# A change to a kernel

A Trainium2 kernel in raw Bass. Each change is traced through the code before it is run; then its result is given, and at the end why.

## The inputs

From the reference program:

~~~python
D_MODEL = 1024
BATCH = 1
SEQ = 256
DEPTH = 2
HEAD_DIM = 64
NUM_BUCKETS = 32
MAX_DISTANCE = 128
N_BIAS_HEADS = 16
A_HEADS = 8
A_KV = 2
A_WINDOW = 128
B_HEADS = 8
B_KV = 2
CMP_BLOCK = 32
CMP_STRIDE = 16
CMP_HIDDEN = 256
SLC_BLOCK = 64
SLC_TOPN = 16
B_WINDOW = 512
C_HEADS = 16
IDX_HEADS = 8
IDX_DIM = 32
C_TOPK_MAX = 256
D_FF = 2816
N_EXPERTS = 8
TOP_K = 2
Q_BLOCK = 128
SLC_Q_CHUNK = 64
ALPHA = (2.0 * DEPTH) ** 0.25
BETA = (8.0 * DEPTH) ** -0.25
LN_EPS = 1e-5
NEG = -1e30
POS_BIG = 1e30
A_Q = A_HEADS * HEAD_DIM
A_KVW = A_KV * HEAD_DIM
B_Q = B_HEADS * HEAD_DIM
B_KVW = B_KV * HEAD_DIM
W_IN0_SIZES = [A_Q, A_KVW, A_KVW, B_Q, 6 * B_KVW, 3 * B_HEADS]
W_IN0_COLS = sum(W_IN0_SIZES)
W_IN1_SIZES = [C_HEADS * HEAD_DIM, HEAD_DIM, HEAD_DIM, IDX_HEADS * IDX_DIM, IDX_DIM, IDX_HEADS]
W_IN1_COLS = sum(W_IN1_SIZES)
CMP_IN = CMP_BLOCK * HEAD_DIM
kernel_name = 'hybrid_swa_nsa_dsa_deepnorm'
f32 = jnp.float32
~~~

The reference program's inputs, by name, type and shape:

~~~text
x: float32 [1, 256, 1024]
rel_bias: float32 [32, 16]
l0_w_in: float32 [1024, 2072]
l0_sinks: float32 [8]
l0_cmpk_pos: float32 [32, 64]
l0_cmpk_w1: float32 [2048, 256]
l0_cmpk_w2: float32 [256, 64]
l0_cmpv_pos: float32 [32, 64]
l0_cmpv_w1: float32 [2048, 256]
l0_cmpv_w2: float32 [256, 64]
l0_w_out: float32 [1024, 1024]
l0_ln1_g: float32 [1024]
l0_ln1_b: float32 [1024]
l0_ffn_gate: float32 [1024, 2816]
l0_ffn_up: float32 [1024, 2816]
l0_ffn_down: float32 [2816, 1024]
l0_ln2_g: float32 [1024]
l0_ln2_b: float32 [1024]
l1_w_in: float32 [1024, 1448]
l1_w_out: float32 [1024, 1024]
l1_ln1_g: float32 [1024]
l1_ln1_b: float32 [1024]
l1_router: float32 [1024, 8]
l1_exp_gate: float32 [8, 1024, 2816]
l1_exp_up: float32 [8, 1024, 2816]
l1_exp_down: float32 [8, 2816, 1024]
l1_ln2_g: float32 [1024]
l1_ln2_b: float32 [1024]
~~~

## The kernel

This version passes the check below. Parts that the changes do not touch are left out, as marked.

~~~python
import math
from contextlib import ExitStack
import numpy as np
import concourse.bass as bass
from concourse import mybir
F32 = mybir.dt.float32
F32R = mybir.dt.float32r
I32 = mybir.dt.int32
ALU = mybir.AluOpType
ACT = mybir.ActivationFunctionType
AX = mybir.AxisListType
P = 128
S = 256
# ... lines 14 to 16 left out
DH = 64
# ... lines 18 to 24 left out
N_CMP = 15
CMP_HID = 256
CMP_PAIRS = 16
# ... lines 28 to 30 left out
SCALE = DH ** -0.5
# ... lines 32 to 39 left out
W_FLOATS = 16576
# ... lines 41 to 46 left out
C_ID, C_FLIP, C_UP, C_IOTA, C_TRI, C_ROW, C_BD = 0, 128, 256, 384, 640, 704, 705
C_COLS = 713
VEC = 384
# ... lines 50 to 57 left out
def chunks_before(slots, block, q, size=NC):
    same = [n for n in range(size) if slots[n] == slots[q]]
    at = same.index(q)
    return size * block + same[at - 1] + 1 if at else size * (block - 1) + same[-1] + 1
def build(nc, t, out, scratch):
    with ExitStack() as ctx:
        def sb(name, shape, dt=F32):
            return ctx.enter_context(nc.sbuf_tensor(name, shape, dt))
        starts = {}
        def area(name, shape):
            made = sb(name, shape)
# ... lines 69 to 74 left out
        W = area("W", [P, W_FLOATS])
# ... lines 76 to 80 left out
        qbuf = sb("qbuf", [P, 8, S])
        kvbuf = sb("kvbuf", [P, 3, S])
        cst = sb("cst", [P, C_COLS])
        ident = cst[:, C_ID:C_ID + P]
        flip = cst[:, C_FLIP:C_FLIP + P]
        upper = cst[:, C_UP:C_UP + P]
        iota = cst[:, C_IOTA:C_IOTA + S]
# ... lines 88 to 99 stand in the diff
        bnst = small[:, 104:128].rearrange("p (a b c) -> p a b c", a=2, b=2)
        mv = small[:, 128:132].rearrange("p (a b) -> p a b", b=2)
        rstd = small[:, 132:134]
        wi = sb("wi", [P, TT, 8])
        overflow = sb("overflow", [P, 1], I32)
        route = sb("route", [P, 64])
        comb = route[:, 0:16].rearrange("p (a b) -> p a b", b=8)
        mask = route[:, 16:32].rearrange("p (a b) -> p a b", b=8)
        rank = route[:, 32:48].rearrange("p (a b) -> p a b", b=8)
        cmp_m = route[:, 0:16]
        cmp_s = route[:, 16:32]
        cmp_c = route[:, 32:48]
        ps = [ctx.enter_context(nc.psum_tensor(f"ps{i}", [P, HALF], F32)) for i in range(8)]
# ... lines 113 to 120 stand in the diff
        w1k = gu[2][:, :].rearrange("p (i n) -> p i n", i=CMP_PAIRS)
        w1v = gu[3][:, :].rearrange("p (i n) -> p i n", i=CMP_PAIRS)
        g1 = gu[1]
        onehot = g1[0:NB, 0:VEC]
        negvec = g1[0:16, VEC:2 * VEC]
        rvec = g1[0:16, 2 * VEC:3 * VEC]
        posrow = g1[0:16, 1152:1408]
# ... lines 128 to 133 stand in the diff
        w2k = g1[:, 2176:2432].rearrange("p (f d) -> p f d", f=2)
        w2v = g1[:, 3728:3856].rearrange("p (f d) -> p f d", f=2)
        hidv = g1[:, 3856:4096].rearrange("p (f n) -> p f n", f=2)
        w_cmp = [d[:, :].rearrange("p (k c) -> p k c", c=4 * P) for d in dn[0:2]]
        gel = g1[:, 2432:3152].rearrange("p (a n) -> p a n", n=120)
        kcbd = g1[:, 3152:3182]
# ... lines 140 to 145 left out
        blk = dn[3][:, 1024:1984].rearrange("p (v i n) -> p v i n", v=2, i=CMP_PAIRS)
# ... lines 147 to 150 left out
        hh = W[:, 14912:15424].rearrange("p (b f) -> p b f", b=2)
# ... lines 152 to 154 left out
        moe_up_hi = [part(f"moe_up_hi{i}", over, first, DN)
                     for i, (over, first) in enumerate((("W", 0), ("W", DN), ("x", 0), ("xT", 0)))]
        dn_hi = [part("ffn_dn_hi", "gu3", 0, 2 * DN), part("moe_dn_hi", "W", GU, 2 * DN)]
        xTh = part("xT_hi", "xT", 0, KD * S)[:, :].rearrange("p (k s) -> p k s", k=KD)
        xTl = part("xT_lo", "W", KD * W1_COLS, KD * S)[:, :].rearrange("p (k s) -> p k s", k=KD)
        hTh = part("hT_hi", "W", 15424, 512)[:, :].rearrange("p (b s q) -> p b s q", b=2, s=2)
        hTl = part("hT_lo", "W", 15936, 512)[:, :].rearrange("p (b s q) -> p b s q", b=2, s=2)
        w_in1 = W[:, 0:KD * W1_COLS].rearrange("p (k c) -> p k c", c=W1_COLS)
# ... lines 163 to 171 left out
        y = W[:, 8192:10240].rearrange("p (a d) -> p a d", a=2)
        xh = part("x_hi", "T8", 0, 2 * D)[:, :].rearrange("p (a d) -> p a d", a=2)
        xl = part("x_lo", "T8", 2 * D, 2 * D)[:, :].rearrange("p (a d) -> p a d", a=2)
        xgh = part("xg_hi", "W", 10240, D)[:, :].rearrange("p (k q) -> p k q", k=KD)
        xgl = part("xg_lo", "W", 11264, D)[:, :].rearrange("p (k q) -> p k q", k=KD)
        yeh = part("ye_hi", "W", 12288, D)
        yel = part("ye_lo", "W", 13312, D)
        pick = part("pick", "W", 14336, 2 * P)[:, :].rearrange("p (a q) -> p a q", a=2)
        pickT = part("pickT", "W", 14592, 2 * P)[:, :].rearrange("p (a q) -> p a q", a=2)
        rt = W[:, 10240:11264].rearrange("p (b n) -> p b n", b=4)
        wr = W[:, 12288:12352].rearrange("p (k e) -> p k e", e=8)
        ones = W[:, 12352:12480]
        ld_x, ld_cst, ld_vec, ld_pos, ld_w2, ld_w1, ld_flat = [sem(n) for n in (
            "ld_x", "ld_cst", "ld_vec", "ld_pos", "ld_w2", "ld_w1", "ld_flat")]
# ... lines 186 to 192 left out
        t8a_made, vec_step = sem("t8a_made"), sem("vec_step")
        blk_made, cmp_pe, cmp_v, cmp_a = sem("blk_made"), sem("cmp_pe"), sem("cmp_v"), sem("cmp_a")
        gates_exp, gates_made = sem("gates_exp"), sem("gates_made")
        at = [{n: sem(f"at{layer}_{n}") for n in (
            "scores", "biased", "negmax", "sink_arg", "exp", "sink_exp", "pt", "pt_v", "pt_a", "o", "o_out")} for layer in range(2)]
# ... lines 198 to 218 left out
        front += [("dup", kv, g, 2 * kv + g, 2) for kv in range(2) for g in range(2)]
# ... lines 220 to 225 left out
            return n // 2
        units0 = [(kind, qt, g) for kind in "ASW" for qt in range(2) for g in range(2)]
        units1 = [("C", qt, c) for qt in range(2) for c in range(4)]
        def heads_of(u):
            kind, qt, g = u
# ... lines 231 to 237 stand in the diff
        def ffn_dn_part(c):
            return 3 * c + 3
        def moe_parts(e):
            return FFN_PARTS + 7 + 3 * NC * e
        def moe_up_part(e, q, h):
# ... lines 243 to 255 left out
        def _(sp):
# ... lines 257 to 259 left out
            for i in range(4):
# ... lines 261 to 267 left out
                if i == 1:
# ... lines 269 to 271 left out
                    src = bass.AP(scratch.tensor, scratch.offset, [[1, P], [VEC, 16], [1, S]])
                    sp.dma_start(flat_T, src).then_inc(ld_flat, 16)
            sp.dma_start(w1k, t["l0_cmpk_w1"].rearrange("(i p) n -> p i n", p=P)).then_inc(ld_w1, 16)
            sp.dma_start(w1v, t["l0_cmpv_w1"].rearrange("(i p) n -> p i n", p=P)).then_inc(ld_w1, 16)
# ... lines 276 to 303 left out
            def expert(e, count, last, start=0):
                for q in range(start, NC):
                    if q + 2 < NC:
                        load_up(e, count, q + 2)
                    elif not last:
# ... lines 309 to 335 left out
        def _(pool):
# ... lines 337 to 342 left out
            for qt in range(TT):
                wk = P * (qt + 1)
                pool.wait_ge(idx_acc, 8 * (qt + 1))
                nc.gpsimd.affine_select(out=score[:, qt, 0:wk], in_=score[:, qt, 0:wk], pattern=[[-1, wk]],
                                        compare_op=ALU.is_ge, fill=NEG, base=P * qt,
                                        channel_multiplier=1).then_inc(idx_causal, 1)
            for i, (_, qt, c) in enumerate(units1):
                wk = P * (qt + 1)
                pool.wait_ge(idx_sel, qt + 1)
                if i >= 2:
                    pool.wait_ge(at[1]["biased"], 4 * (i - 1))
                dst = ts8[:, i % 2, 0:4 * wk].rearrange("p (h k) -> p h k", h=4)
                nc.gpsimd.tensor_tensor(dst, T8[:, 4 * c:4 * c + 4, S - wk:S], rep(sel[:, qt, 0:wk], 4),
                                        ALU.add).then_inc(ts_made, 1)
        def copy_front(eng, copy, j, ready):
# ... lines 358 to 362 left out
            elif kind == "xT":
                copy(xT[:, 2 * job[1]:2 * job[1] + 2, :], bank[:, :].rearrange("p (k s) -> p k s", k=2))\
                    .then_inc(ready, 1)
            elif kind == "colsA":
                copy(job[1][:, job[2], :], bank[:, 0:S]).then_inc(ready, 1)
            elif kind == "cols":
                copy(job[1], bank[:, 0:S]).then_inc(ready, 1)
            elif kind == "dup":
# ... lines 371 to 373 left out
            elif kind == "v":
# ... lines 375 to 379 left out
            elif kind == "flip":
                copy(T8[:, 2 * job[1]:2 * job[1] + 2, :], bank[:, :].rearrange("p (h k) -> p h k", h=2))\
                    .then_inc(ready, 1)
        def copy_p1(eng, copy, j, ready):
# ... lines 384 to 387 left out
            elif job[0] == "k":
                copy(kT1, bank[:, 0:S]).then_inc(ready, 1)
            elif job[0] == "qi":
                copy(qiT[:, job[1], :], bank[:, 0:S]).then_inc(ready, 1)
            elif job[0] == "ki":
                copy(kiT, bank[:, 0:S]).then_inc(ready, 1)
            else:
                copy(v1[:, job[1], :], bank[:, 0:DH])
                copy(wi[:, job[1], :], bank[:, DH:DH + 8]).then_inc(ready, 1)
# ... lines 397 to 405 stand in the diff
                return nc.scalar.copy(dst, src)
            act.dma_start(relb, t["rel_bias"]).then_inc(ld_vec, 16)
            act.dma_start(onehot, t["vecs"][:, 0:VEC]).then_inc(ld_vec, 16)
            act.dma_start(negvec, t["vecs"][0:16, VEC:2 * VEC]).then_inc(ld_vec, 16)
            act.dma_start(posrow[:, 0:P], t["l0_cmpk_pos"].rearrange("(i j) d -> i (j d)", j=2)).then_inc(ld_pos, 16)
# ... lines 411 to 418 left out
            act.dma_start(w_out, t["l0_w_out"].rearrange("(k p) c -> p k c", p=P)).then_inc(ld_wout, 16)
            act.wait_ge(front_v, v_jobs(NF))
            act.wait_ge(front_a, a_jobs(NF))
            nc.scalar.activation(gates, gates, ACT.Exp, scale=-1.0).then_inc(gates_exp, 1)
            def exps(a, units, i):
# ... lines 424 to 439 stand in the diff
                if i >= 2:
# ... lines 441 to 456 stand in the diff
                act.wait_ge(lnx[i]["var"], 1)
                nc.scalar.activation(rstd, rstd, ACT.Sqrt).then_inc(lnx[i]["sd"], 1)
            def ln_params(i, g, b):
                act.dma_start(lnp[:, 0, :], to_all(t[g], D)).then_inc(ld_lnp, 16)
                act.dma_start(lnp[:, 1, :], to_all(t[b], D)).then_inc(ld_lnp, 16)
# ... lines 462 to 516 left out
            for qt in range(TT):
                wk = P * (qt + 1)
                for i in range(4):
                    n = 4 * qt + i
                    act.wait_ge(idx_pe, qt + 1)
                    if n >= 2:
# ... lines 523 to 533 stand in the diff
                copy_tr(act, copy, 3, j, tr[3]["a"])
            act.wait_ge(outp[1], 4)
            act.dma_start(wr, t["l1_router"].rearrange("(k p) e -> p k e", p=P)).then_inc(ld_wr, 16)
            layer_norm_sd(2)
            for j in (1, 3):
                copy_tr(act, copy, 4, j, tr[4]["a"])
            act.wait_ge(lnx[2]["x"], TT)
            ln_params(3, "l1_ln2_g", "l1_ln2_b")
            for tt in range(TT):
                act.wait_ge(logits_v, tt + 1)
                nc.scalar.activation(comb[:, tt, :], comb[:, tt, :], ACT.Exp,
                                     bias=rank[:, tt, 0:1]).then_inc(route_exp, 1)
# ... lines 546 to 629 left out
        def _(dve):
            steps = [0]
            def link(ins):
                steps[0] += 1
                ins.then_inc(vec_step, 1)
                dve.wait_ge(vec_step, steps[0])
            def copy(dst, src):
                return nc.vector.tensor_copy(dst, src)
            v = nc.vector
            link(v.memset(kcbd, 0.0))
            link(v.memset(csc, INV_SCALE * NEG))
            dve.wait_ge(front_pe, 1)
            dve.wait_ge(ld_vec, 48)
            v.scalar_tensor_tensor(out=rvec, in0=ps[0][0:16, 0:VEC], scalar=INV_SCALE, in1=negvec,
                                   op0=ALU.mult, op1=ALU.add).then_inc(front_v, 1)
# ... lines 645 to 648 left out
            for kv in range(2):
                for half in range(2):
                    src = kt2[:, kv].rearrange("p g (n i two) -> p i g n two", i=8, two=2)
                    src = src[:, :, :, half:half + N_CMP, 0]
                    dst = blk[:, kv, 8 * half:8 * half + 8, :].rearrange("p i (g n) -> p i g n", g=2)
                    pos = rep_last(pos2[:, kv, 8 * half:8 * half + 8], N_CMP)
                    for g in range(2):
                        v.tensor_tensor(dst[:, :, g, :], src[:, :, g, :], pos, ALU.add)\
                            .then_inc(blk_made, 1)
            dve.wait_ge(gates_exp, 1)
            link(v.tensor_scalar(gates, gates, 1.0, None, ALU.add))
            v.reciprocal(gates, gates).then_inc(gates_made, 1)
            def bias_scores(a, units, i):
                u = units[i]
                kind, qt, g = u
                wk = P * (qt + 1)
# ... lines 665 to 670 stand in the diff
                    if i == 0:
                        dve.wait_ge(ld_w2, 48)
                if kind == "C":
                    dve.wait_ge(ts_made, i + 1)
                for s, h in enumerate(heads_of(u)):
                    if kind == "A":
                        bias = T8a[:, h, :] if qt else T8[:, h, P:S]
                    elif kind == "C":
                        bias = ts8[:, i % 2, (h - 4 * g) * wk:(h - 4 * g + 1) * wk]
                    else:
# ... lines 681 to 687 stand in the diff
                v.tensor_scalar(neg[:, i % 2, :], mx[:, i % 2, :], -1.0, None, ALU.mult).then_inc(a["negmax"], 1)
                if kind == "A":
                    dve.wait_ge(a["negmax"], i + 1)
                    if i >= 2:
                        dve.wait_ge(a["sink_exp"], i - 1)
                    v.tensor_tensor(sk[:, i % 2, :], sinks[:, 4 * g:4 * g + 4], neg[:, i % 2, :], ALU.add)\
                        .then_inc(a["sink_arg"], 1)
            def pt_copy(a, units, i):
                nk = units[i][1] + 1
                dve.wait_ge(a["pt"], i + 1)
                if i >= 2:
                    dve.wait_ge(a["o"], i - 1)
                src = ps[4][:, :].rearrange("p (h k q) -> p h k q", h=2, k=2)[:, :, 0:nk, :]
                copy(pT[:, i % 2, 0:2, 0:nk, :], src).then_inc(a["pt_v"], 1)
            def mix_out(a, units, i):
                kind, qt, g = units[i]
                dve.wait_ge(a["exp"], 4 * (i + 1))
# ... lines 705 to 714 stand in the diff
                    link(v.tensor_tensor(cf, cf, gates[:, qt, br:br + 4], ALU.mult))
                dve.wait_ge(a["o"], i + 1)
                src = ps[6][:, 0:S].rearrange("p (h d) -> p h d", h=4)
                cfb = rep_last(cf, DH)
                if kind == "C":
                    dst = mix[:, qt, S * g:S * (g + 1)].rearrange("p (r f d) -> p f r d", r=2, f=2)
                    v.tensor_tensor(dst, src.rearrange("p (f r) d -> p f r d", f=2),
                                    cfb.rearrange("p (f r) d -> p f r d", f=2), ALU.mult).then_inc(a["o_out"], 1)
                    return
                base = (0 if kind == "A" else HALF) + S * g
                dst = mix[:, qt, base:base + S].rearrange("p (h d) -> p h d", h=4)
                if kind == "W":
                    tmp = otmp.rearrange("p (h d) -> p h d", h=4)
                    v.tensor_tensor(tmp, src, cfb, ALU.mult).then_inc(a["o_out"], 1)
                    dve.wait_ge(a["o_out"], i + 1)
                    link(v.tensor_tensor(dst, dst, tmp, ALU.add))
                else:
                    v.tensor_tensor(dst, src, cfb, ALU.mult).then_inc(a["o_out"], 1)
            cn = [0]
            def cstep(ins):
                cn[0] += 1
                ins.then_inc(cmp_v, 1)
                dve.wait_ge(cmp_v, cn[0])
# ... lines 738 to 748 stand in the diff
                    cstep(v.tensor_tensor(gel[:, 5, :], gel[:, 4, :], gel[:, 0, :], ALU.mult))
                    src = gel[:, 5, 60:120].rearrange("p (f n) -> p f n", f=2)
# ... lines 751 to 764 stand in the diff
                    bias = T8[:, 8:16, :].rearrange("p (g j) k -> p j g k", g=2)
                    cstep(v.tensor_tensor(sc[:, 0, :, :, 0:7], src[:, 0, :, :, 0:7],
                                          bias[:, :, :, P + first::16], ALU.add))
                    cstep(v.tensor_tensor(sc[:, 1], src[:, 1], bias[:, :, :, first::16], ALU.add))
# ... lines 769 to 775 stand in the diff
                    cstep(v.reciprocal(cmp_c, cmp_s))
                    gate = gates[:, :, 0:8].rearrange("p a (g j) -> p a j g", g=2)
                    c4 = cmp_c.rearrange("p (a j g) -> p a j g", a=2, j=4)
# ... lines 779 to 804 stand in the diff
                for tt in range(TT):
                    for half in range(2):
                        n = 2 * tt + half
                        dve.wait_ge(sems, need(n))
                        dst = x[:, tt, half * HALF:(half + 1) * HALF]
                        link(v.scalar_tensor_tensor(out=dst, in0=dst, scalar=ALPHA, in1=ps[banks + n][:, :],
                                                    op0=ALU.mult, op1=ALU.add))
            def layer_norm(i, z):
                for tt in range(TT):
                    for half in range(2):
                        link(v.bn_stats(bnst[:, tt, half, :], z[:, tt, half * HALF:(half + 1) * HALF]))
                    link(v.bn_aggr(mv[:, tt, :], bnst[:, tt, :, :]))
                v.tensor_scalar(rstd, mv[:, :, 1], EPS, None, ALU.add).then_inc(lnx[i]["var"], 1)
                dve.wait_ge(lnx[i]["sd"], 1)
                link(v.reciprocal(rstd, rstd))
                dve.wait_ge(ld_lnp, 32 * (i + 1))
                for tt in range(TT):
                    link(v.tensor_scalar(z[:, tt, :], z[:, tt, :], mv[:, tt, 0:1], rstd[:, tt:tt + 1],
                                         ALU.subtract, ALU.mult))
                    link(v.tensor_tensor(z[:, tt, :], z[:, tt, :], lnp[:, 0, :], ALU.mult))
                    v.tensor_tensor(z[:, tt, :], z[:, tt, :], lnp[:, 1, :], ALU.add).then_inc(lnx[i]["x"], 1)
# ... lines 826 to 829 left out
            def low(dst, src, hi):
                return v.tensor_tensor(dst, src, hi.bitcast(F32), ALU.subtract)
# ... lines 832 to 875 left out
            for qt in range(TT):
                wk = P * (qt + 1)
                sc = score[:, qt, 0:wk]
                for i in range(4):
                    n = 4 * qt + i
                    dve.wait_ge(idx_relu, n + 1)
                    for r in range(2):
                        h = i + 4 * r
                        src, w = relu[:, n % 2, r, 0:wk], wi[:, qt, h:h + 1]
                        if i == 0 and r == 0:
                            ins = v.tensor_scalar(sc, src, w, None, ALU.mult)
                        else:
                            ins = v.scalar_tensor_tensor(out=sc, in0=src, scalar=w, in1=sc, op0=ALU.mult,
                                                         op1=ALU.add)
                        ins.then_inc(idx_acc, 1)
                        dve.wait_ge(idx_acc, 2 * n + r + 1)
            for qt in range(TT):
                wk = P * (qt + 1)
                sc = score[:, qt, 0:wk]
                dve.wait_ge(idx_causal, qt + 1)
                for _ in range(TOPK // 8):
                    link(v.max(m8, sc))
# ... lines 898 to 910 stand in the diff
            out_add(2, outp[1], lambda n: n + 1)
            layer_norm(2, x)
            for j in (0, 2):
                copy_tr(dve, copy, 4, j, tr[4]["v"])
            dve.wait_ge(outp[1], 4)
# ... lines 916 to 922 left out
            link(copy(mask, ps[4][:, 0:16].rearrange("p (a e) -> p a e", a=2)))
            for tt in range(TT):
# ... lines 925 to 928 left out
                link(v.tensor_tensor(r8, other, own, ALU.is_gt))
                link(v.tensor_tensor(e8, other, own, ALU.is_equal))
                link(v.tensor_tensor(e8, e8, tri8, ALU.mult))
                link(v.tensor_tensor(r8, r8, e8, ALU.add))
                link(v.tensor_reduce(rank[:, tt, 0:1], lg, AX.X, ALU.max))
                link(v.tensor_scalar(rank[:, tt, 0:1], rank[:, tt, 0:1], -1.0, None, ALU.mult))
                copy(comb[:, tt, :], lg).then_inc(logits_v, 1)
                dve.wait_ge(route_exp, tt + 1)
                link(v.tensor_reduce(rank[:, tt, :], r8, AX.X, ALU.add))
                link(v.tensor_scalar(mask[:, tt, :], rank[:, tt, :], 1.5, None, ALU.is_lt))
                link(v.tensor_tensor(comb[:, tt, :], comb[:, tt, :], mask[:, tt, :], ALU.mult))
                s1 = rt[:, 2 * tt, 64:65]
                link(v.tensor_reduce(s1, comb[:, tt, :], AX.X, ALU.add))
                link(v.reciprocal(s1, s1))
# ... lines 943 to 945 left out
            link(copy(rank, ps[5][:, 0:16].rearrange("p (a e) -> p a e", a=2)))
            cnt = rt[:, 0, 66:67]
            link(v.tensor_reduce(cnt, ps[5][:, 16:24], AX.X, ALU.max))
# ... lines 949 to 978 left out
            def add_scattered(e, ex):
                col = slice(ex, ex + 1) if isinstance(ex, int) else bass.ds(ex, 1)
                for n, bank in enumerate((6, 7, 4, 5)):
# ... lines 982 to 984 left out
                    v.scalar_tensor_tensor(out=dst, in0=ps[bank][:, :], scalar=comb[:, tt, col], in1=dst,
                                           op0=ALU.mult, op1=ALU.add).then_inc(y_added, 1)
# ... lines 987 to 1039 left out
        def _(pe):
            mm = nc.tensor.matmul
            def over_k(dst, lhsT, rhs):
                for k in range(KD):
                    last = mm(dst, lhsT(k), rhs(k), start=(k == 0), stop=(k == KD - 1))
                return last
            def transposes(i, src):
                for j in range(4):
                    for kk in range(2):
                        for tt in range(TT):
                            n = 2 * kk + tt
                            last = nc.tensor.transpose(ps[j][:, n * P:(n + 1) * P],
                                                       src[:, tt, (2 * j + kk) * P:(2 * j + kk + 1) * P], ident)
# ... lines 1053 to 1055 left out
            for j, job in enumerate(front):
# ... lines 1057 to 1059 left out
                if kind in ("colsA", "cols", "dup", "v") and "xT" not in seen:
                    seen.add("xT")
# ... lines 1062 to 1064 left out
                if piece is not None and piece not in seen:
                    seen.add(piece)
                    pe.wait_ge(ld_win[piece], 32 if piece == 2 else 16)
                if kind == "rvec":
                    pe.wait_ge(ld_vec, 48)
                    last = mm(bank[0:16, 0:VEC], relb, onehot, start=True, stop=True)
                elif kind == "pos":
                    pe.wait_ge(ld_pos, 32)
                    for n in range(2):
                        last = nc.tensor.transpose(bank[:, 16 * n:16 * n + 16], posrow[:, P * n:P * n + P],
                                                   ident[0:16, 0:16])
                elif kind == "xT":
                    pe.wait_ge(ld_x, 16)
                    for kk in range(2):
                        for tt in range(TT):
                            n = 2 * kk + tt
                            last = nc.tensor.transpose(bank[:, n * P:(n + 1) * P],
                                                       x[:, tt, (2 * job[1] + kk) * P:(2 * job[1] + kk + 1) * P],
                                                       ident)
                elif kind in ("colsA", "cols"):
                    c = job[-2]
                    last = over_k(bank[:, 0:S], lambda k: w_in0[:, k, c:c + P], lambda k: xT[:, k, :])
                elif kind == "dup":
                    c = P * job[3]
                    last = over_k(bank[:, 0:S], lambda k: w_cmp[k // 4][:, k % 4, c:c + P], lambda k: xT[:, k, :])
                elif kind == "v":
# ... lines 1091 to 1094 left out
                elif kind == "flip":
                    pe.wait_ge(ld_flat, 16)
                    last = mm(bank[:, :], flip, flat_T[:, 2 * job[1]:2 * job[1] + 2, :], start=True, stop=True)
# ... lines 1098 to 1100 left out
            def scores(a, units, i):
                kind, qt, g = units[i]
                wk = P * (qt + 1)
# ... lines 1104 to 1106 left out
                for s in order:
                    h = heads_of(units[i])[s]
                    if kind == "C":
                        r = slice(DH * (h % 2), DH * (h % 2) + DH)
                        q, k = qbuf[r, h // 2, qt * P:(qt + 1) * P], kT1[r, 0:wk]
                    else:
                        r = slice(DH * g, DH * g + DH)
                        q = (qaT if kind == "A" else qbT)[r, s, qt * P:(qt + 1) * P]
                        k = {"A": kaT, "S": ksT, "W": kwT}[kind][r, 0:wk]
                    last = mm(ps[2 * (i % 2) + s // 2][:, (s % 2) * S:(s % 2) * S + wk], q, k, start=True, stop=True)
                last.then_inc(a["scores"], 1)
            def turn(a, units, i):
                u = units[i]
                pe.wait_ge(a["exp"], 4 * (i + 1))
                if i >= 1:
                    pe.wait_ge(a["pt_v"], i)
                    pe.wait_ge(a["pt_a"], i)
                for s in range(4):
# ... lines 1125 to 1131 stand in the diff
                pe.wait_ge(a["pt_v"], i + 1)
                pe.wait_ge(a["pt_a"], i + 1)
                if i >= 1:
                    pe.wait_ge(a["o_out"], i)
                for s in range(4):
                    for kt in range(qt + 1):
                        vv = v1[:, kt, :] if kind == "C" else \
                            {"A": va, "S": vs, "W": vw}[kind][:, kt, DH * g:DH * g + DH]
                        last = mm(ps[6][:, s * DH:(s + 1) * DH], pT[:, i % 2, s, kt, :], vv,
# ... lines 1141 to 1156 stand in the diff
                    for f in range(2):
                        mm(ps[7][:, 0:30], w2k[:, f, :], hid[:, 0, f, :], start=(f == 0), stop=(f == 1))
# ... lines 1159 to 1189 stand in the diff
                pe.wait_ge(tr[2 * i + 1]["v"], 2)
                pe.wait_ge(tr[2 * i + 1]["a"], 2)
                pe.wait_ge(ld_wout, 16 * (i + 1))
                for tt in range(TT):
                    for half in range(2):
                        over_k(ps[4 + 2 * tt + half][:, :], lambda k: xT[:, k, tt * P:(tt + 1) * P],
                               lambda k: w_out[:, k, half * HALF:(half + 1) * HALF]).then_inc(outp[i], 1)
            pe.wait_ge(cmp_v, CMP_DONE["mixed1"])
# ... lines 1198 to 1202 left out
            def three(dst, a_hi, a_lo, b_hi, b_lo, start, stop):
                mm(dst, a_hi, b_hi, start=start, stop=False)
                mm(dst, a_hi, b_lo, start=False, stop=False)
                return mm(dst, a_lo, b_hi, start=False, stop=stop)
# ... lines 1207 to 1232 left out
            def ffn_turn(q):
# ... lines 1234 to 1236 left out
                for s in range(2):
                    last = nc.tensor.transpose(ps[3][:, s * P:(s + 1) * P], hh[:, q % 2, s * P:(s + 1) * P], ident)
# ... lines 1239 to 1259 left out
            for j, job in enumerate(proj1):
# ... lines 1261 to 1268 left out
                else:
# ... lines 1270 to 1272 left out
                    elif job[0] == "k":
                        def lhsT(k):
                            return w_in1[:, k, K1:K1 + P]
                    elif job[0] == "qi":
# ... lines 1277 to 1285 left out
            for qt in range(TT):
                wk = P * (qt + 1)
                if qt:
                    pe.wait_ge(idx_relu, 4)
                for h in range(8):
                    r = slice(32 * (h % 4), 32 * (h % 4) + 32)
                    last = mm(ps[h % 4][:, (h // 4) * S:(h // 4) * S + wk], qiT[r, h // 4, qt * P:(qt + 1) * P],
                              kiT[r, 0:wk], start=True, stop=True)
# ... lines 1294 to 1306 stand in the diff
            pe.wait_ge(lnx[2]["x"], TT)
            transposes(4, x)
            pe.wait_ge(tr[4]["v"], 2)
            pe.wait_ge(tr[4]["a"], 2)
            pe.wait_ge(ld_wr, 16)
# ... lines 1312 to 1317 left out
            mm(ps[5][:, 0:8], upper, mask[:, 0, :], start=True, stop=True)
            mm(ps[5][:, 8:16], ones, mask[:, 0, :], start=True, stop=False)
            mm(ps[5][:, 8:16], upper, mask[:, 1, :], start=False, stop=True)
            mm(ps[5][:, 16:24], ones, mask[:, 0, :], start=True, stop=False)
            mm(ps[5][:, 16:24], ones, mask[:, 1, :], start=False, stop=True).then_inc(rank_pe, 1)
# ... lines 1323 to 1326 left out
            def moe_turn(e, q):
                pe.wait_ge(moe_h, NC * e + q + 1)
                wait_for_chunks(pe, moe_hTl, NC * e + q)
                for s in range(2):
                    last = nc.tensor.transpose(ps[2][:, s * P:(s + 1) * P], hh[:, q % NC % 2, s * P:(s + 1) * P],
                                               ident)
# ... lines 1333 to 1339 left out
            def gather(e):
                pe.wait_ge(pick_made, 2 * e + 2)
                for k in range(KD):
                    for tt in range(TT):
                        for src in (xh, xl):
                            last = mm(ps[6 + k // 4][:, (k % 4) * P:(k % 4 + 1) * P],
                                      src[:, tt, k * P:(k + 1) * P], pick[:, tt, :],
                                      start=(tt == 0 and src is xh), stop=(tt == TT - 1 and src is xl))
                last.then_inc(gathered, 1)
            def turn_picks(e):
                for tt in range(TT):
                    last = nc.tensor.transpose(ps[3][:, tt * P:(tt + 1) * P], pick[:, tt, :].bitcast(F32), ident)
                last.then_inc(pickT_pe, 1)
            def scatter(e):
                pe.wait_ge(pickT_a, e + 1)
                for n, bank in enumerate((6, 7, 4, 5)):
# ... lines 1356 to 1359 left out
                    mm(ps[bank][:, :], pickT[:, tt, :], yeh[:, cols], start=True, stop=False)
                    mm(ps[bank][:, :], pickT[:, tt, :], yel[:, cols], start=False, stop=True)\
# ... lines 1362 to 1400 left out
def constants():
# ... lines 1402 to 1409 left out
    c[:, C_BD:C_BD + 8] = (i[:, None] // N_CMP) == np.arange(8)[None, :]
# ... lines 1411 to 1445 left out
def kernel(**inputs):
# ... lines 1447 to 1455 left out
    scratch = nc.dram_tensor("bias_rows", (16, VEC), F32, kind="Internal").ap()
# ... lines 1457 to 1459 left out
~~~

## The check

Each version is built for the chip and then run in the instruction-level simulator with its race detector on. The run must end, and the outputs must be finite and agree with the reference within bounds. A version can fail by a data race, a semaphore race, a deadlock, NaN or inf, wrong values, a read of memory that it has not written, or a refusal by the build. The simulator fills memory that was never written with NaN and refuses most reads of bytes that still belong to an earlier tile.

## Change 1, to the kernel above

~~~diff
--- before.py
+++ after.py
@@ -88,12 +88,12 @@
         tri8 = cst[:, C_TRI:C_TRI + 64].rearrange("p (a b) -> p a b", b=8)
         rowvalid = cst[:, C_ROW:C_ROW + 1]
         bdmask = cst[:, C_BD:C_BD + 8]
-        small = sb("small", [P, 136])
+        small = sb("small", [P, 152])
         mx = small[:, 0:8].rearrange("p (a b) -> p a b", b=4)
         neg = small[:, 8:16].rearrange("p (a b) -> p a b", b=4)
-        sums = small[:, 16:24].rearrange("p (a b) -> p a b", b=4)
-        sk = small[:, 24:32].rearrange("p (a b) -> p a b", b=4)
-        ske = small[:, 32:40].rearrange("p (a b) -> p a b", b=4)
+        sums = small[:, 136:152].rearrange("p (a b) -> p a b", b=4)
+        sk = small[:, 16:24].rearrange("p (a b) -> p a b", b=4)
+        ske = small[:, 24:40].rearrange("p (a b) -> p a b", b=4)
         coef = small[:, 40:48].rearrange("p (a b) -> p a b", b=4)
         gates = small[:, 48:96].rearrange("p (a b) -> p a b", b=24)
         sinks = small[:, 96:104]
@@ -113,8 +113,7 @@
         w_in0 = W[:, 0:KD * W0_COLS].rearrange("p (k c) -> p k c", c=W0_COLS)
         w_out = W[:, 0:KD * D].rearrange("p (k c) -> p k c", c=D)
         o = KD * D
-        s_sb = W[:, o:o + 2048].rearrange("p (b h k) -> p b h k", b=2, h=4)
-        p_sb = W[:, o + 2048:o + 4096].rearrange("p (b n) -> p b n", b=2)
+        s_sb = W[:, o:o + 4096].rearrange("p (b h k) -> p b h k", b=4, h=4)
         pT = W[:, o + 4096:o + 6144].rearrange("p (b h k q) -> p b h k q", b=2, h=4, k=2)
         mix = W[:, o + 6144:o + 8192].rearrange("p (a d) -> p a d", a=2)
         flat_T = gu[0][:, :].rearrange("p (h k) -> p h k", h=16)
@@ -128,6 +127,7 @@
         vcbd = g1[0:120, 0:512]
         cPT = g1[0:120, 512:768].rearrange("p (a q) -> p a q", a=2)
         ctmp = g1[:, 768:1280]
+        hid_rows = ctmp[0:2 * N_CMP, :]
         va = g1[:, 1408:1664].rearrange("p (a d) -> p a d", a=2)
         vs = g1[:, 1664:1920].rearrange("p (a d) -> p a d", a=2)
         vw = g1[:, 1920:2176].rearrange("p (a d) -> p a d", a=2)
@@ -231,7 +231,8 @@
             return [4 * g, 4 * g + 2, 4 * g + 1, 4 * g + 3] if kind == "C" else list(range(4 * g, 4 * g + 4))
         proj1 = [("q", m) for m in range(8)] + [("k",), ("qi", 0), ("qi", 1), ("ki",), ("v", 0), ("v", 1)]
         NP1 = len(proj1)
-        CMP_DONE = {"z": 4, "gelu": 9, "kv": 12, "centred": 16, "coef": 20, "turned": 21, "taken0": 22, "mixed1": 25}
+        CMP_DONE = {"hidden": 1, "z": 5, "gelu": 10, "kv": 13, "centred": 17, "coef": 21, "turned": 22,
+                    "taken0": 23, "mixed1": 26}
         FFN_PARTS = 3 * NC
         def ffn_up_part(c, h):
             return 3 * c + h + 1 if c else h + 1
@@ -397,9 +398,6 @@
         def copy_tr(eng, copy, i, j, ready):
             eng.wait_ge(tr[i]["pe"], j + 1)
             copy(xT[:, 2 * j:2 * j + 2, :], ps[j][:, :].rearrange("p (k s) -> p k s", k=2)).then_inc(ready, 1)
-        def unit_p(u, i):
-            wk = P * (u[1] + 1)
-            return p_sb[:, i % 2, 0:4 * wk].rearrange("p (h k) -> p h k", h=4)
         @block.scalar
         def _(act):
             def copy(dst, src):
@@ -424,16 +422,15 @@
                 u = units[i]
                 wk = P * (u[1] + 1)
                 act.wait_ge(a["negmax"], i + 1)
-                if i >= 2:
-                    act.wait_ge(a["pt"], i - 1)
-                    act.wait_ge(a["o_out"], i - 1)
+                if i >= 4:
+                    act.wait_ge(a["o_out"], i - 3)
                 for h in range(4):
-                    nc.scalar.activation(unit_p(u, i)[:, h, :], s_sb[:, i % 2, h, 0:wk], ACT.Exp,
+                    nc.scalar.activation(s_sb[:, i % 4, h, 0:wk], s_sb[:, i % 4, h, 0:wk], ACT.Exp,
                                          bias=neg[:, i % 2, h:h + 1],
-                                         accum_out=sums[:, i % 2, h:h + 1]).then_inc(a["exp"], 1)
+                                         accum_out=sums[:, i % 4, h:h + 1]).then_inc(a["exp"], 1)
                 if u[0] == "A":
                     act.wait_ge(a["sink_arg"], i + 1)
-                    nc.scalar.activation(ske[:, i % 2, :], sk[:, i % 2, :], ACT.Exp).then_inc(a["sink_exp"], 1)
+                    nc.scalar.activation(ske[:, i % 4, :], sk[:, i % 2, :], ACT.Exp).then_inc(a["sink_exp"], 1)
             def pt_copy(a, units, i):
                 nk = units[i][1] + 1
                 act.wait_ge(a["pt"], i + 1)
@@ -441,16 +438,16 @@
                     act.wait_ge(a["o"], i - 1)
                 src = ps[5][:, :].rearrange("p (h k q) -> p h k q", h=2, k=2)[:, :, 0:nk, :]
                 copy(pT[:, i % 2, 2:4, 0:nk, :], src).then_inc(a["pt_a"], 1)
-            for i in range(len(units0) + 1):
+            for i in range(len(units0) + 2):
                 if i < len(units0):
                     exps(at[0], units0, i)
-                if i >= 1:
-                    pt_copy(at[0], units0, i - 1)
-                if i == 3:
+                if i >= 2:
+                    pt_copy(at[0], units0, i - 2)
+                if i == 4:
                     act.wait_ge(cmp_v, CMP_DONE["z"])
                     nc.scalar.activation(gel[:, 3, :], gel[:, 2, :], ACT.Exp,
                                          scale=-2.0 * math.sqrt(2.0 / math.pi)).then_inc(cmp_a, 1)
-                if i == 7:
+                if i == 8:
                     act.wait_ge(cmp_v, CMP_DONE["centred"])
                     nc.scalar.activation(csc, csc, ACT.Exp, scale=SCALE).then_inc(cmp_a, 1)
             def layer_norm_sd(i):
@@ -523,11 +520,11 @@
                         act.wait_ge(idx_acc, 2 * (n - 1))
                     src = ps[i][:, :].rearrange("p (h k) -> p h k", h=2)[:, :, 0:wk]
                     nc.scalar.activation(relu[:, n % 2, :, 0:wk], src, ACT.Relu).then_inc(idx_relu, 1)
-            for i in range(len(units1) + 1):
+            for i in range(len(units1) + 2):
                 if i < len(units1):
                     exps(at[1], units1, i)
-                if i >= 1:
-                    pt_copy(at[1], units1, i - 1)
+                if i >= 2:
+                    pt_copy(at[1], units1, i - 2)
             act.wait_ge(tr[3]["pe"], 4)
             ln_params(2, "l1_ln1_g", "l1_ln1_b")
             for j in (1, 3):
@@ -665,6 +662,8 @@
                 dve.wait_ge(a["scores"], i + 1)
                 if i >= 2:
                     dve.wait_ge(a["exp"], 4 * (i - 1))
+                if i >= 4:
+                    dve.wait_ge(a["pt"], i - 3)
                 if kind == "A" and i < 4:
                     if qt:
                         dve.wait_ge(t8a_made, 2)
@@ -681,7 +680,7 @@
                         bias = T8[:, 8 + h, S - wk:S]
                     src = ps[2 * (i % 2) + s // 2][:, (s % 2) * S:(s % 2) * S + wk]
                     init = sinks[:, h:h + 1] if kind == "A" else -3e38
-                    v.tensor_tensor_reduce(out=s_sb[:, i % 2, s, 0:wk], in0=src, in1=bias, scale=SCALE, scalar=init,
+                    v.tensor_tensor_reduce(out=s_sb[:, i % 4, s, 0:wk], in0=src, in1=bias, scale=SCALE, scalar=init,
                                            op0=ALU.add, op1=ALU.max, accum_out=mx[:, i % 2, s:s + 1])\
                         .then_inc(a["biased"], 1)
                 dve.wait_ge(a["biased"], 4 * (i + 1))
@@ -705,10 +704,10 @@
                 cf = coef[:, i % 2, :]
                 if kind == "A":
                     dve.wait_ge(a["sink_exp"], i + 1)
-                    link(v.tensor_tensor(cf, sums[:, i % 2, :], ske[:, i % 2, :], ALU.add))
+                    link(v.tensor_tensor(cf, sums[:, i % 4, :], ske[:, i % 4, :], ALU.add))
                     link(v.reciprocal(cf, cf))
                 else:
-                    link(v.reciprocal(cf, sums[:, i % 2, :]))
+                    link(v.reciprocal(cf, sums[:, i % 4, :]))
                 if kind in "SW":
                     dve.wait_ge(gates_made, 1)
                     br = 8 * (1 if kind == "S" else 2) + 4 * g
@@ -738,11 +737,14 @@
             def cmp_step(k):
                 if k == 0:
                     dve.wait_ge(cmp_pe, 1)
+                    cstep(copy(hid_rows, ps[7][0:2 * N_CMP, :]))
+                elif k == 1:
+                    dve.wait_ge(cmp_pe, 2)
                     cstep(copy(gel[:, 0, :], ps[7][:, 0:120]))
                     cstep(v.tensor_tensor(gel[:, 1, :], gel[:, 0, :], gel[:, 0, :], ALU.mult))
                     cstep(v.tensor_scalar(gel[:, 2, :], gel[:, 1, :], 0.044715, 1.0, ALU.mult, ALU.add))
                     cstep(v.tensor_tensor(gel[:, 2, :], gel[:, 2, :], gel[:, 0, :], ALU.mult))
-                elif k == 1:
+                elif k == 2:
                     dve.wait_ge(cmp_a, 1)
                     cstep(v.tensor_scalar(gel[:, 4, :], gel[:, 3, :], 1.0, None, ALU.add))
                     cstep(v.reciprocal(gel[:, 4, :], gel[:, 4, :]))
@@ -751,14 +753,14 @@
                     dst = hidv.rearrange("p f (r n) -> p f r n", r=4)
                     for f in range(2):
                         cstep(copy(dst[:, f], rep(src[:, f, :], 4)))
-                elif k == 2:
-                    dve.wait_ge(cmp_pe, 2)
+                elif k == 3:
+                    dve.wait_ge(cmp_pe, 3)
                     cstep(copy(kcbd[0:DH, 0:N_CMP], ps[7][0:DH, 0:N_CMP]))
                     cstep(copy(kcbd[DH:P, N_CMP:2 * N_CMP], ps[7][DH:P, N_CMP:2 * N_CMP]))
                     cstep(v.tensor_tensor(vcbd.rearrange("p (h d) -> p h d", h=8), rep(ps[7][0:120, DH:2 * DH], 8),
                                           rep_last(bdmask[0:120, :], DH), ALU.mult))
-                elif k == 3:
-                    dve.wait_ge(cmp_pe, 3)
+                elif k == 4:
+                    dve.wait_ge(cmp_pe, 4)
                     sc = csc.rearrange("p (a j g n) -> p a j g n", a=2, j=4, g=2)
                     src = ps[7][:, 0:240].rearrange("p (a j g n) -> p a j g n", a=2, j=4, g=2)
                     first = 2 * 16 - 1
@@ -769,7 +771,7 @@
                     sc3 = csc.rearrange("p (h n) -> p h n", n=N_CMP)
                     cstep(v.tensor_reduce(cmp_m, sc3, AX.X, ALU.max))
                     cstep(v.tensor_tensor(sc3, sc3, rep_last(cmp_m, N_CMP), ALU.subtract))
-                elif k == 4:
+                elif k == 5:
                     dve.wait_ge(cmp_a, 2)
                     sc3 = csc.rearrange("p (h n) -> p h n", n=N_CMP)
                     cstep(v.tensor_reduce(cmp_s, sc3, AX.X, ALU.add))
@@ -779,26 +781,26 @@
                     dve.wait_ge(gates_made, 1)
                     cstep(v.tensor_tensor(c4, c4, gate, ALU.mult))
                     cstep(v.tensor_scalar(cmp_c[:, 0:8], cmp_c[:, 0:8], rowvalid, None, ALU.mult))
-                elif k == 5:
-                    dve.wait_ge(cmp_pe, 4)
+                elif k == 6:
+                    dve.wait_ge(cmp_pe, 5)
                     cstep(copy(cPT, ps[7][0:120, 0:2 * P].rearrange("p (a q) -> p a q", a=2)))
                 else:
-                    qt = k - 6
-                    dve.wait_ge(cmp_pe, 5 + qt)
+                    qt = k - 7
+                    dve.wait_ge(cmp_pe, 6 + qt)
                     cstep(v.tensor_tensor(ctmp.rearrange("p (h d) -> p h d", h=8),
                                           ps[7][:, :].rearrange("p (h d) -> p h d", h=8),
                                           rep_last(cmp_c[:, 8 * qt:8 * qt + 8], DH), ALU.mult))
                     dst = mix[:, qt, HALF:D].rearrange("p (g j d) -> p j g d", g=2, j=4)
                     cstep(v.tensor_tensor(dst, dst, ctmp.rearrange("p (j g d) -> p j g d", j=4, g=2), ALU.add))
-            CMP_AT = {2: 0, 4: 1, 5: 2, 6: 3, 8: 4, 10: 5, 12: 6, 13: 7}
+            CMP_AT = {2: 0, 3: 1, 5: 2, 6: 3, 7: 4, 9: 5, 10: 6, 12: 7, 13: 8}
             n0 = len(units0)
-            for i in range(n0 + 2):
+            for i in range(n0 + 3):
                 if i < n0:
                     bias_scores(at[0], units0, i)
-                if 1 <= i <= n0:
-                    pt_copy(at[0], units0, i - 1)
-                if i >= 2:
-                    mix_out(at[0], units0, i - 2)
+                if 2 <= i <= n0 + 1:
+                    pt_copy(at[0], units0, i - 2)
+                if i >= 3:
+                    mix_out(at[0], units0, i - 3)
                 if i in CMP_AT:
                     cmp_step(CMP_AT[i])
             def out_add(i, sems, need, banks=4):
@@ -898,13 +900,13 @@
                     link(v.match_replace(sc, m8, sc, TAKEN))
                 v.tensor_scalar(sel[:, qt, 0:wk], sc, -2e38, INV_SCALE * NEG, ALU.is_gt, ALU.mult).then_inc(idx_sel, 1)
             n1 = len(units1)
-            for i in range(n1 + 2):
+            for i in range(n1 + 3):
                 if i < n1:
                     bias_scores(at[1], units1, i)
-                if 1 <= i <= n1:
-                    pt_copy(at[1], units1, i - 1)
-                if i >= 2:
-                    mix_out(at[1], units1, i - 2)
+                if 2 <= i <= n1 + 1:
+                    pt_copy(at[1], units1, i - 2)
+                if i >= 3:
+                    mix_out(at[1], units1, i - 3)
             for j in (0, 2):
                 copy_tr(dve, copy, 3, j, tr[3]["v"])
             dve.wait_ge(lnx[1]["x"], TT)
@@ -1125,7 +1127,7 @@
                     for kt in range(u[1] + 1):
                         n = 2 * (s % 2) + kt
                         last = nc.tensor.transpose(ps[4 + s // 2][:, n * P:(n + 1) * P],
-                                                   unit_p(u, i)[:, s, kt * P:(kt + 1) * P], ident)
+                                                   s_sb[:, i % 4, s, kt * P:(kt + 1) * P], ident)
                 last.then_inc(a["pt"], 1)
             def sum_values(a, units, i):
                 kind, qt, g = units[i]
@@ -1141,16 +1143,21 @@
                                   start=(kt == 0), stop=(kt == qt))
                 last.then_inc(a["o"], 1)
             def compressed(k):
-                if k == 0:
-                    pe.wait_ge(blk_made, 8)
-                    pe.wait_ge(ld_w1, 32)
-                    for kv in range(2):
-                        for f in range(2):
-                            n = 30 * (2 * kv + f)
-                            for i in range(CMP_PAIRS):
-                                last = mm(ps[7][:, n:n + 30], (w1k, w1v)[kv][:, i, f * P:(f + 1) * P],
-                                          blk[:, kv, i, :], start=(i == 0), stop=(i == CMP_PAIRS - 1))
-                elif k == 1:
+                if k <= 1:
+                    if k == 0:
+                        pe.wait_ge(blk_made, 8)
+                        pe.wait_ge(ld_w1, 32)
+                    for i in range(CMP_PAIRS):
+                        last = mm(ps[7][0:2 * N_CMP, CMP_HID * k:CMP_HID * (k + 1)], blk[:, k, i, :],
+                                  (w1k, w1v)[k][:, i, :], start=(i == 0), stop=(i == CMP_PAIRS - 1))
+                    if k == 0:
+                        return
+                elif k == 2:
+                    pe.wait_ge(cmp_v, CMP_DONE["hidden"])
+                    for n in range(4):
+                        last = nc.tensor.transpose(ps[7][:, 2 * N_CMP * n:2 * N_CMP * (n + 1)],
+                                                   hid_rows[:, P * n:P * (n + 1)], ident[0:2 * N_CMP, 0:2 * N_CMP])
+                elif k == 3:
                     pe.wait_ge(cmp_v, CMP_DONE["gelu"])
                     pe.wait_ge(ld_w2, 48)
                     hid = gel[:, 5, :].rearrange("p (v f n) -> p v f n", v=2, f=2)
@@ -1159,31 +1166,31 @@
                     for f in range(2):
                         last = mm(ps[7][0:120, DH:2 * DH], hidv[:, f, :], w2v[:, f, :],
                                   start=(f == 0), stop=(f == 1))
-                elif k == 2:
+                elif k == 4:
                     pe.wait_ge(cmp_v, CMP_DONE["kv"])
                     for qt in range(TT):
                         for j in range(4):
                             n = 120 * qt + 30 * j
                             last = mm(ps[7][:, n:n + 30], qbT[:, j, qt * P:(qt + 1) * P], kcbd, start=True, stop=True)
-                elif k == 3:
+                elif k == 5:
                     pe.wait_ge(cmp_a, 2)
                     for qt in range(TT):
                         last = nc.tensor.transpose(ps[7][0:120, qt * P:(qt + 1) * P], csc[:, 120 * qt:120 * qt + 120],
                                                    ident)
                 else:
-                    qt = k - 4
+                    qt = k - 6
                     pe.wait_ge(cmp_v, CMP_DONE["taken0" if qt else "turned"])
                     last = mm(ps[7][:, :], cPT[:, qt, :], vcbd, start=True, stop=True)
                 last.then_inc(cmp_pe, 1)
-            CMP_AT = {1: 0, 4: 1, 5: 2, 8: 3, 11: 4, 12: 5}
+            CMP_AT = {0: 0, 1: 1, 3: 2, 5: 3, 6: 4, 9: 5, 11: 6, 12: 7}
             n0 = len(units0)
-            for i in range(n0 + 2):
+            for i in range(n0 + 3):
                 if i < n0:
                     scores(at[0], units0, i)
-                if 1 <= i <= n0:
-                    turn(at[0], units0, i - 1)
-                if i >= 2:
-                    sum_values(at[0], units0, i - 2)
+                if 2 <= i <= n0 + 1:
+                    turn(at[0], units0, i - 2)
+                if i >= 3:
+                    sum_values(at[0], units0, i - 3)
                 if i in CMP_AT:
                     compressed(CMP_AT[i])
             def out_proj(i):
@@ -1294,13 +1301,13 @@
                 last.then_inc(idx_pe, 1)
             pe.wait_ge(idx_relu, 8)
             n1 = len(units1)
-            for i in range(n1 + 2):
+            for i in range(n1 + 3):
                 if i < n1:
                     scores(at[1], units1, i)
-                if 1 <= i <= n1:
-                    turn(at[1], units1, i - 1)
-                if i >= 2:
-                    sum_values(at[1], units1, i - 2)
+                if 2 <= i <= n1 + 1:
+                    turn(at[1], units1, i - 2)
+                if i >= 3:
+                    sum_values(at[1], units1, i - 3)
             pe.wait_ge(at[1]["o_out"], n1)
             transposes(3, mix)
             out_proj(1)
~~~

### Trace

1. The hunks, in order.
- `small` grows to 152 columns; `sums` becomes 136:152, `sk` 16:24, `ske` 24:40 (four slots for `sums` and `ske`).
- `s_sb` becomes four slots over W[o:o+4096]; `p_sb` goes.
- `hid_rows` is a 30-row view of `ctmp`, g1[:, 768:1280].
- `CMP_DONE` gains "hidden" and moves the rest up by one.
- `unit_p` goes. ACT `exps` runs in place in `s_sb[i % 4]`, waiting on `o_out` for i >= 4.
- ACT loops get one more trip, `pt_copy` lags by 2, and the gelu and softmax exps move to i == 4 and 8.
- DVE `bias_scores` adds a wait on `pt` and writes slot i % 4; `mix_out` reads slot i % 4.
- `cmp_step` gains a step, and DVE's `CMP_AT` becomes 2, 3, 5, 6, 7, 9, 10, 12, 13.
- DVE and PE loops lag by 2 and 3 over n + 3 trips in both layers.
- PE `turn` reads `s_sb[i % 4]`. `compressed` computes the hidden rows in ps[7][0:30] and then transposes them.

2. Layout. `s_sb` needs 4 * 4 * 256 = 4096 floats, exactly the old `s_sb` plus `p_sb`. In `small`, 16:24, 24:40, coef 40:48, gates 48:96, sinks 96:104, bnst 104:128, mv 128:132, rstd 132:134 and 136:152 are disjoint. Growth is 64 bytes per partition.

3. Can slot i % 4 of `s_sb` be overwritten before `turn(i-4)` reads it? For i = 4, `dve.wait_ge(a["pt"], i - 3)` waits for 1, which `turn(0)` posts on its last transpose. For i = 11 it waits for 8, which is `turn(7)`. Closed. The in-place exp of unit i follows `negmax` i + 1, which follows the wait on `biased` 4 * (i + 1). `turn(i)` waits for `exp` 4 * (i + 1).

4. `sums[i % 4]` and `ske[i % 4]` are last read by the first coefficient instruction of `mix_out(i-4)`. ACT waits for `o_out` >= i - 3, posted later in that same `mix_out`, after a link. `neg` and `mx` keep two slots, and DVE waits for `exp` 4 * (i - 1), which covers unit i - 2. `sk` waits for `sink_exp` i - 1. The A units are 0 to 3, so `sink_exp` is never asked for past 4. Closed.

5. Does the new skew close a cycle? At trip i, PE runs scores(i), turn(i-2), sum_values(i-3); DVE runs bias(i), pt_copy(i-2), mix_out(i-3); ACT runs exps(i), pt_copy(i-2).
- bias(i) needs turn(i-4), PE trip i-2, and exps(i-2).
- turn(i-2) needs exps(i-2) and the copies of unit i-3, all from earlier trips.
- pt_copy(i-2) needs turn(i-2), same trip, and `o` i - 3, from sum_values(i-4).
- sum_values(i-3) needs the copies of unit i-3 (trip i-1) and `o_out` i - 3 from mix_out(i-4).
- mix_out(i-3) needs sum_values(i-3), same trip.
Trip 2, trip 7 and trip 14 (mix_out(11), the last) all resolve. No cycle.

6. Compressed branch, counts. `compressed(0)` returns without increment, so `cmp_pe` is k after compressed(k), up to 7. DVE waits for 1, 2, 3, 4, 5, then 6 and 7. `cmp_v`: 1; +4 = 5; +5 (add, reciprocal, product, two copies) = 10; +3 = 13; +4 = 17; +4 = 21; 22; 23, 24; 25, 26. All agree with `CMP_DONE`.
Placement: PE trip 5 needs 10 from DVE trip 5, whose `mix_out(2)` needs sum_values(2), earlier in PE trip 5. PE trip 6 needs 13 in the same pattern. PE trip 9 needs `cmp_a` 2 from ACT trip 8. PE trip 12 needs 23 from DVE trip 12, after `mix_out(9)`, whose sum_values(9) precedes it. No cycle.

7. Operands of the new hidden product. lhsT `blk[:, k, i, :]` is [128, 30] and rhs [128, 256]. The output is ps[7][0:30, 256k:256k+256], and the two together are 512 fp32, one bank. The Trainium skill's PSUM page says that a first matmul clears the written-bits of the whole bank over its quadrants. The second group's start therefore clears the first group's bits. The first group is already complete and takes no further matmul, so its data stay. The transposes take [30, 128] with a 30 x 30 identity into [128, 30] at column 30n. Column block n = 2 * kv + f matches `gel` n = 120. DVE's copy of the rows posts "hidden" before PE overwrites ps[7]. Closed. Whether ps[7] is free of front copies at trip 0 depends on waits in left-out lines.

8. `hid_rows` covers `rvec` and part of `posrow`. `posrow` was read by the front transposes, before `compressed(1)` in PE order. The flip jobs waited for `ld_flat`, the load back of the scratch rows that came from `rvec`. DVE writes after `cmp_pe` 1. `ctmp` next receives data at step 7, long after compressed(2) read the rows. Closed by those waits, so far as the lines are printed.

9. The mix accumulation. S units 4 to 7 assign mix[:, qt, 512 + 256g:] at trips 7 to 10. W units 8 to 11 add at trips 11 to 14. cmp_step(7) at trip 12 adds to qt 0 after `mix_out(9)` ended in a link. cmp_step(8) at trip 13 adds to qt 1 after `mix_out(10)`. All are additions after the S assignments, so the sum is right inside DVE.

10. Who tells PE that `mix` is complete? After the loop PE runs `pe.wait_ge(cmp_v, CMP_DONE["mixed1"])`, now 26. Before the change, DVE had trips 0 to 13. Trip 13 ran `mix_out(11)` and then cmp_step(7), so the last `cmp_v` increment came after the last addition to `mix`. Now `CMP_AT` has `13: 8`, while `mix_out(11)` runs at trip 14, since `if i >= 3: mix_out(..., i - 3)` with i up to 14. So `cmp_v` reaches 26 before unit 11's output is even computed.

11. Does another signal cover it? For unit 11, ("W", 1, 1), the lines are `v.tensor_tensor(tmp, src, cfb, ALU.mult).then_inc(a["o_out"], 1)`, then `link(v.tensor_tensor(dst, dst, tmp, ALU.add))`. Here dst is mix[:, 1, 768:1024]. The add posts only `vec_step`. Even a wait for `o_out` 12 would be met by the product, before the add finishes. On PE, `sum_values(11)` at trip 14 waits for `pt_v` and `pt_a` 12 and `o_out` 11, nothing later. Then comes the wait for 26, already met or about to be. Lines 1198 to 1202 follow, left out; `out_proj` waits on tr[1], so the layer-0 transposes of `mix` belong there. A `vec_step` wait there is not visible, and every printed PE wait is on a named stage semaphore.

12. The overlap is real. `transposes` reads `src[:, tt, (2 * j + kk) * P:...]`; j = 3, tt = 1 reads columns 768 to 1023, exactly unit 11's dst. DVE must wait for `o` 12, run the product into `tmp`, wait, and then add, while PE goes straight from sum_values(11) to the transposes. Nothing printed orders the add's write against PE's read. DVE's `copy_tr` afterwards waits for PE, not the other way round.

13. Layer 1 has no such add. `kind == "C"` posts `o_out` on the write of `mix` itself, and PE waits for `o_out` n1 = 8. Closed.

14. Weighing. Slots, counts, skew and the new hidden product hold. The fault is that the "mixed1" wait used to come last on DVE and now comes one trip before the last W unit's addition. The missing order exists on every schedule, so the race detector should report the DVE write and the PE read of mix[:, 1, 768:1024] before wrong values are compared. The remaining doubt is a wait in the left-out lines 1198 to 1202. The forecast is a data race.

Verdict before the run: it fails with a data race (chance of passing: 8 in 100).

### Result

The version failed with a data race.

~~~text
RaceCondition: Single-core race (core 0)
WRITE(W) without proper synchronization with prior op READ(W) which is PE instruction #453, but this WRITE is only synchronized with PE instructions through #439.
Prior Instruction I-4785 :  PE Matmult out=[dt.float32@ps3_set+128:[[512, 128], [1, 128]]] in=[dt.float32@cst_set:[[713, 128], [1, 128]], dt.float32@W_set+16128:[[16576, 128], [1, 128]]] start_tensor_calc=True stop_tensor_calc=True is_transpose=True tile_size=(128, 128) tile_position=(0, 0) 
Current Instruction I-2623 : DVE TensorTensor wait:S[at0_o_out]>=12 out=[dt.float32@W_set+16128:[[16576, 128], [1, 256]]] in=[dt.float32@W_set+16128:[[16576, 128], [1, 256]], dt.float32@gu1_set+3424:[[4096, 128], [1, 256]]] op=AluOpType.add  update:S[vec_step]++1
~~~

## Trying a fix

Steps 10 to 12 found this fault. `W` column 16128 is 8192 + 6144 + 1024 + 768, `mix[:, 1, 768]`. DVE I-2623 is unit 11's `tensor_tensor(dst, dst, tmp, ALU.add)`; PE I-4785 (#453) transposes it. The repair tried here puts `cmp_v` 26 after that add.

~~~diff
--- before.py
+++ after.py
@@ -793,5 +793,5 @@
                     dst = mix[:, qt, HALF:D].rearrange("p (g j d) -> p j g d", g=2, j=4)
                     cstep(v.tensor_tensor(dst, dst, ctmp.rearrange("p (j g d) -> p j g d", j=4, g=2), ALU.add))
-            CMP_AT = {2: 0, 3: 1, 5: 2, 6: 3, 7: 4, 9: 5, 10: 6, 12: 7, 13: 8}
+            CMP_AT = {2: 0, 3: 1, 5: 2, 6: 3, 7: 4, 9: 5, 10: 6, 12: 7, 14: 8}
             n0 = len(units0)
             for i in range(n0 + 3):
~~~

At trip 14 `mix_out(11)` ends in a `link`, and `cmp_step(8)` then brings `cmp_v` to 26, so PE's transposes follow unit 11's add. `CMP_DONE` keeps its counts. No cycle arises: `cmp_pe` 7 comes from PE trip 12, and `sum_values(11)` does not wait for step 8. Layer 1 signals on its own write. The remaining risk is a second fault behind the race, likely in left-out lines; a pass is expected. Chance of passing: 90 in 100.

The patched version passed the check.

The run confirms that with `14: 8` PE's transposes of layer 0's `mix` follow unit 11's add, and that the move closes no cycle; the patched version was not run on a chip. The patch cures the fault. It gives up only the earlier place of `cmp_step(8)` in trip 13; slots, skew and hidden product stay. The code shows no other place to mend, since layer 1 has no such add.

## Why change 1 failed

Where a wait for one count is all that orders a reader after a buffer's writes, the count must be reached only once every one of those writes has completed. The last `cstep` used to come after `mix_out(11)`, whose `link` waits for the add. The rule comes from the code's counts and the message. The Trainium skill's architecture page says that engines run in parallel and synchronize only through semaphores, so a chip could transpose `mix` without the last branch's share (not run).

The trace in hindsight. The forecast was right, and by the real cause. Steps 10 and 12 decided it, and both hold.

Step 11 rested on the left-out lines after the wait for 26, which might have held another wait. The message settles that: PE's read is not ordered with the add. Steps 7 and 8 left doubts about earlier users of ps[7] and of the `hid_rows` bytes. The patched version keeps both changes and passes, so the simulator found no fault there.

To carry over. When a software-pipelined loop gains a stage of lag, recheck every completion count that stood for "all earlier work on this engine is done": the count must still be reached only once the last shifted write to the buffer has completed, or another wait of the reader must cover that write.
